# A change to a kernel

A Trainium2 kernel in raw Bass. Each change is traced through the code before it is run; then its result is given, and at the end why.

## The inputs

From the reference program:

~~~python
D_MODEL = 1024
BATCH = 1
SEQ = 256
DEPTH = 2
D_MIX = D_MODEL
HEAD_DIM = 64
A_HEADS = 6
A_DIM = A_HEADS * HEAD_DIM
IDX_HEADS = 4
IDX_DIM = 64
TOPK_MAX = 256
Q_BLOCK = 128
B_HEADS = 6
B_DK = 64
B_DV = 64
B_DIM = B_HEADS * B_DV
HGRN_CHUNK = 64
C_GROUPS = 4
C_DIM = D_MIX - A_DIM - B_DIM
C_GROUP_DIM = C_DIM // C_GROUPS
C_CHUNK = 128
ROPE_THETA = 10000.0
F_DENSE = 2816
N_EXPERTS = 8
TOP_K = 2
F_EXPERT = 3584
N_DENSE = (DEPTH + 1) // 2
N_MOE = DEPTH // 2
EPS = 1e-6
IN_WIDTHS = (A_DIM, HEAD_DIM, HEAD_DIM, IDX_HEADS * IDX_DIM, IDX_DIM, IDX_HEADS, B_HEADS * B_DK, B_HEADS * B_DK, B_HEADS * B_DV, B_HEADS * B_DV, 2 * C_DIM)
IN_DIM = sum(IN_WIDTHS)
NSA_HEADS = 6
NSA_KV_GROUPS = 2
NSA_REP = NSA_HEADS // NSA_KV_GROUPS
N_BRANCH = 3
CMP_LEN = 32
CMP_STRIDE = 16
CMP_HIDDEN = 2 * HEAD_DIM
SEL_BLOCK = 64
SEL_TOP_N = 16
WINDOW = 512
NSA_Q_BLOCK = 32
MLA_HEADS = 5
MLA_Q_RANK = 256
MLA_KV_RANK = 128
MLA_NOPE_DIM = 64
MLA_ROPE_DIM = 32
MLA_V_DIM = 64
def setup_inputs(seed=0):
    out = dict(first_inputs(seed))
    for name, value in second_inputs(seed + 1).items():
        if name != "x":
            out[name + "_2"] = value
    return out
def setup_inputs(seed=0):
    import zlib
    import numpy as np
    out = dict(_drawn_inputs(seed))
    spreads = {}
    factors = {'hgrn_out_norm': 5.238,
     'gmlp_vnorm_g': 7.005,
     'gmlp_vnorm_b': 5.12,
     'gmlp_b_s': 7.888,
     'ln1_gain_2': 2.981,
     'cmp_pos_k_2': 8.0,
     'cmp_pos_v_2': 11.847,
     'mla_q_norm_2': 8.0,
     'mla_kv_norm_2': 8.0,
     'ret_gn_gain_2': 6.437,
     'ln2_gain_2': 4.414}
    for name, (base, spread) in spreads.items():
        noise = np.random.default_rng([zlib.crc32(name.encode()), seed]).standard_normal(out[name].shape)
        drawn = base * np.exp(spread * noise) if base else spread * noise
        out[name] = __import__('jax').numpy.asarray(drawn.astype(out[name].dtype))
    for name, factor in factors.items():
        out[name] = (out[name] * factor).astype(out[name].dtype)
    return out
~~~

## The kernel

This version passes the check below. Parts that the changes do not touch are left out, as marked.

~~~python
from contextlib import ExitStack
import numpy as np
import concourse.bass as bass
from concourse import mybir
F32 = mybir.dt.float32
I32 = mybir.dt.int32
ALU = mybir.AluOpType
ACT = mybir.ActivationFunctionType
AX = mybir.AxisListType.X
P = 128
S = 256
D = 1024
# ... lines 13 to 19 left out
F_DENSE, F_EXPERT, D_FF, NE = 2816, 3584, 4096, 8
# ... lines 21 to 30 left out
    def add(name, a):
        a = np.asarray(a, np.float32)
        a = a.reshape(a.shape[0], -1)
        if a.shape[0] < P:
            a = np.concatenate([a, np.zeros((P - a.shape[0], a.shape[1]), np.float32)])
        CONST[name] = (sum(x.shape[1] for x in parts), a.shape[1])
        parts.append(a)
# ... lines 38 to 54 left out
    def rates(theta, dim, heads, at, width=P):
# ... lines 56 to 88 left out
    at = [0, 0, 0]
# ... lines 90 to 119 left out
    before = [("ada", 0, i) for i in range(4)]
    experts, after = [], []
# ... lines 122 to 157 left out
PLACE = {item: n for n, item in enumerate(BEFORE)}
# ... lines 159 to 162 left out
        self.known, self.names, self.last = known, {}, {}
    def up(self, engine, *name):
        self.last[engine] = self.last.get(engine, 0) + 1
        if name:
            assert (engine, *name) not in self.names, name
            self.names[(engine, *name)] = self.last[engine]
        return 1
    def at(self, engine, *name):
        if self.known is None:
            return 1
        return self.known[(engine, *name)]
    def now(self, engine):
        return self.last[engine]
def program(nc, given, out, known, stop=None, dumps=None):
    count = Counts(known)
    up, at, now = count.up, count.at, count.now
    with ExitStack() as ctx:
# ... lines 180 to 197 left out
        acc = ctx.enter_context(nc.psum_tensor("acc", [P, 4, 512], F32))
        wrk = ctx.enter_context(nc.psum_tensor("wrk", [P, 4, 512], F32))
# ... lines 200 to 219 left out
        freed_by_pe = sem("freed_by_pe")
        freed_by_dve = sem("freed_by_dve")
        pe_done, act_done = sem("pe_done"), sem("act_done")
        dve_done, pool_done = sem("dve_done"), sem("pool_done")
# ... lines 224 to 275 left out
        def slot_of(item):
            return ring[:, PLACE[item] % SLOTS, :]
# ... lines 278 to 282 left out
        def loads(item):
# ... lines 284 to 302 left out
            if kind in ("sgate", "srise"):
                n, first = P * d_pairs(item[1]), S * item[1]
# ... lines 305 to 384 left out
        def body_sync(sp):
# ... lines 386 to 400 left out
            if stop is None:
# ... lines 402 to 419 left out
                with sp.Fori(1, NE) as e:
                    which = sp.value_load(m_order[0:1, bass.ds(e, 1)], min_val=0, max_val=NE - 1)
# ... lines 422 to 437 left out
        ident, ones, headsum = K("ident"), K("ones"), K("headsum")
        rstd = mixT[:, 0, :]
        def settle(eng, name, s):
            eng.wait_ge(s, now(name))
# ... lines 442 to 530 left out
        def ada_vec_pe(pe, i, bank, bank_read):
# ... lines 532 to 540 left out
            for later in range(2):
                for q in range(4):
                    k = 2 * q + later
                    mm = pe.matmul(acc[32 * q:32 * q + 32, bank, :], weights[:, k, :], w[:, k, :], start=not later, stop=bool(later),
                                   skip_group_check=True)
# ... lines 546 to 551 left out
        def ada_sum_pe(pe, i, place, place_read):
# ... lines 553 to 555 left out
            for j in range(4):
                mm = pe.matmul(place[:, j:j + 1], part_sum[i % 2][:, j * P:(j + 1) * P], ones[:, 0:1], start=True, stop=True,
                               skip_group_check=True)
# ... lines 559 to 598 left out
        def ada_end_dve(dve, l, first, last):
            dve.wait_ge(pe_done, at("pe", "ada", 12 * l + last))
            a, b = 4 * first, 4 * last + 4
            dve.tensor_tensor(mods[:, l, a:b], ada_bank(12 * l + last)[:, a:b], columns("b_ada", 48 * l + a, b - a), ALU.add)\
               .then_inc(dve_done, up("dve", "mods", l, last))
# ... lines 604 to 629 left out
        def keep_busy_pe(pe, n, bank=acc):
# ... lines 631 to 662 left out
        def joint_norm_act(act, x_ready):
# ... lines 664 to 670 left out
            act.activation(first_spread, first_spread, ACT.Sqrt).then_inc(act_done, up("act", "first root"))
# ... lines 672 to 700 left out
        def project_pe(pe, tag, plan, i, bank, bank_read):
# ... lines 702 to 714 left out
            if i + 1 == len(plan) or plan[i + 1][1] != item:
                mm.then_inc(freed_by_pe, 1)
# ... lines 717 to 728 left out
        def project_act(act, tag, plan, i, bank):
            name, item, mode, cols, m, p0, places = plan[i]
            if i + 1 == len(plan) or plan[i + 1][1] != item:
                act.wait_ge(freed_by_pe, freeing(item))
# ... lines 733 to 777 left out
        def outproj_last_pe(pe, tag, item, h, ks):
# ... lines 779 to 785 left out
            mm.then_inc(freed_by_pe, 1)
        def residual_dve(dve, tag, gate_of, waits):
            for m in range(KD):
# ... lines 789 to 793 left out
                ins.then_inc(dve_done, up("dve", "residual", tag, m))
        def out_waits(tag, items):
            return [(freed_by_pe, freeing(items[m // 4])) if m % 4 >= 2 else (pe_done, at("pe", "out", tag, m | 1))
                    for m in range(KD)]
        Z = lambda o, *shape: carve(SCR, o, *shape)
# ... lines 799 to 820 left out
        def att_turn_pe(pe, tag, u, b):
# ... lines 822 to 830 left out
            mm.then_inc(pe_done, up("pe", "turned", tag, u))
# ... lines 832 to 914 left out
        def att_act(act, tag, branches, beside=lambda u: None):
            def exps(u, b):
                act.wait_ge(dve_done, at("dve", "masked", tag, u))
                if u >= 2:
                    act.wait_ge(pe_done, at("pe", "turned", tag, u - 2))
# ... lines 920 to 924 left out
            for u, b in enumerate(branches):
# ... lines 926 to 928 left out
                act.wait_ge(pe_done, at("pe", "turned", tag, u))
# ... lines 930 to 942 left out
        def plan1(l):
            items = [("in1", l, i) for i in range(len(IN1))]
# ... lines 945 to 1034 left out
        def gmlp_turn_pe(pe, l):
# ... lines 1036 to 1041 left out
            mm.then_inc(pe_done, up("pe", "ws turned", l))
        def gmlp_mix_pe(pe, l):
# ... lines 1044 to 1046 left out
            for j in range(2):
# ... lines 1048 to 1052 left out
                for p in range(2):
                    i, p0 = 2 * j + p, HD * p
                    mm = pe.matmul(acc[p0:p0 + HD, j, 0:S].rearrange("p (n t) -> p n t", n=2), ones[0:1, 0:HD],
                                   bs[:, i * P:(i + 1) * P].unsqueeze(1).broadcast_to([1, 2, P]), start=False, stop=True,
                                   skip_group_check=True)
                if j == 0:
                    mm.then_inc(pe_done, up("pe", "mixed", l, j))
                else:
                    mm.then_inc(freed_by_pe, 1)
# ... lines 1062 to 1084 left out
        def gmlp_turned_dve(dve, l):
            g_row, b_row, ws, bs, wsT = gmlp_parts(l)
            dve.wait_ge(pe_done, at("pe", "ws turned", l))
            dve.tensor_tensor(wsT, acc[:, 0, :].rearrange("p (g t) -> p g t", g=4),
                              K("upper").unsqueeze(1).broadcast_to([P, 4, P]), ALU.mult).then_inc(dve_done, up("dve", "wsT", l))
        def gmlp_out_dve(dve, l):
            for j in range(2):
                if j == 0:
                    dve.wait_ge(pe_done, at("pe", "mixed", l, 0))
                else:
                    dve.wait_ge(freed_by_pe, freeing(("gmlp", l)))
# ... lines 1096 to 1118 left out
        def turn_values_pe(pe, l):
# ... lines 1120 to 1123 left out
            mm.then_inc(pe_done, up("pe", "v turned", l))
# ... lines 1125 to 1135 left out
        def turn_keys_pe(pe, l):
# ... lines 1137 to 1141 left out
            mm.then_inc(pe_done, up("pe", "k turned", l))
        def kv_pe(pe, l, a):
# ... lines 1144 to 1150 left out
            for t in range(2):
                for turn in range(2):
                    for h in range(2):
                        r = HD * ((h + turn) % 2)
                        mm = pe.matmul(acc[HD * h:HD * h + HD, 2 + r // HD, S * t:S * t + S], r_kT[r:r + HD, 2 * a + t, HD * h:HD * h + HD],
                                       r_pick[4 * a + 2 * h + t][r:r + HD].rearrange("p b v -> p (b v)"), start=True, stop=True,
                                       skip_group_check=True)
# ... lines 1158 to 1181 left out
        def head_sums_pe(pe, l):
# ... lines 1183 to 1187 left out
            mm.then_inc(pe_done, up("pe", "o sums", l))
# ... lines 1189 to 1197 left out
        def turned_values_act(act, l):
            act.wait_ge(pe_done, at("pe", "v turned", l))
# ... lines 1200 to 1204 left out
        def turned_keys_act(act, l):
            act.wait_ge(pe_done, at("pe", "k turned", l))
# ... lines 1207 to 1288 left out
        def head_norm_dve(dve, l):
# ... lines 1290 to 1292 left out
            dve.wait_ge(pe_done, at("pe", "o sums", l))
# ... lines 1294 to 1315 left out
        PRODUCT = {1: wrk[:, 0, :], 2: wrk[:, 1, :], 5: wrk[:, 2, :], 6: acc[:, 0, :], 7: acc[:, 1, :], 3: acc[:, 2, :], 4: acc[:, 3, :]}
        UP_ORDER, LAST_ORDER = (1, 2, 5, 6, 7, 3, 4), (1, 6, 5, 7, 2, 4, 3)
# ... lines 1318 to 1340 left out
        def d_stationary(n):
            raw = d_blocks(n)
# ... lines 1343 to 1353 left out
        def dense_rise_pe(pe, n):
            stationary = d_stationary(n)
            moving = {1: hT[:, 0:4, 0:P], 2: hT[:, 4:8, 0:P], 3: token_sums[:, 3], 4: hT[:, 4:8, P:S],
# ... lines 1357 to 1372 left out
            mm.then_inc(freed_by_pe, 2)
        DENSE_TILES = DENSE_ACTS.rearrange("p h a s -> p (h a) s")
        DOWN_GROUPS = ffn_groups(F_DENSE)
        def dense_down_pe(pe, g):
            f, n = DOWN_GROUPS[g]
            last = g == len(DOWN_GROUPS) - 1
# ... lines 1379 to 1390 left out
            mm.then_inc(freed_by_pe, 1)
# ... lines 1392 to 1406 left out
        def dense_act(act):
            for n in range(D_RISES):
                w = P * d_pairs(d_unit(n))
                act.wait_ge(d_produced, 6 * n + 1)
                act.activation(d_kept[n % 2][:, 0:w], PRODUCT[1][:, 0:w], ACT.Copy).then_inc(d_first_kept, 1)
# ... lines 1412 to 1417 left out
        def d_weight_sums_dve(dve, n):
            raw = d_blocks(n)
# ... lines 1420 to 1422 left out
            for out_, a, b in ((t1, raw[0, 1], raw[0, 0]), (t3, raw[1, 1], raw[0, 1])):
                dve.tensor_tensor(out_, a, b, ALU.subtract).then_inc(d_first_sums, 1)
            for out_, a, b, wait in ((t2, raw[1, 1], t1, (d_first_sums, 2 * n + 1)), (t4, raw[1, 0], t2, (d_weight_sums, 2 * n + 1))):
                dve.wait_ge(*wait)
                dve.tensor_tensor(out_, a, b, ALU.subtract).then_inc(d_weight_sums, 1)
# ... lines 1428 to 1437 left out
        def d_combine_dve(dve, n):
# ... lines 1439 to 1444 left out
            first, v2, v3, v4 = split(d_kept[n % 2]), split(d_u2), split(d_u3), split(d_u4)
# ... lines 1446 to 1449 left out
            dve.tensor_tensor(z_(0, 0), p2, first, ALU.add).then_inc(d_combined, 1)
# ... lines 1451 to 1453 left out
            dve.tensor_tensor(v2, p6, first, ALU.add).then_inc(d_combined, 1)
            dve.wait_ge(d_combined, 7 * n + 2)
            dve.tensor_tensor(v4, p5, v2, ALU.add).then_inc(d_combined, 1)
            dve.wait_ge(d_produced, 6 * n + 5)
            dve.tensor_tensor(v3, p7, v2, ALU.add).then_inc(d_combined, 1)
            dve.wait_ge(d_combined, 7 * n + 4)
            dve.tensor_tensor(z_(1, 1), p5, v3, ALU.add).then_inc(d_combined, 1)
            dve.wait_ge(d_produced, 6 * n + 6)
            dve.tensor_tensor(z_(1, 0), p3, v4, ALU.add).then_inc(d_combined, 1)
            dve.wait_ge(freed_by_pe, freeing(d_room(n)))
            dve.tensor_tensor(z_(0, 1), p4, v3, ALU.add).then_inc(d_combined, 1)
# ... lines 1465 to 1472 left out
        def dense_dve(dve):
# ... lines 1474 to 1482 left out
            for m in range(KD):
                dve.wait_ge(*down_wait(m))
                dve.scalar_tensor_tensor(xT[:, m, :], accv[:, m, :], mods[:, 0, 40 + m:41 + m], xT[:, m, :], ALU.mult, ALU.add)\
                   .then_inc(dve_done, up("dve", "residual", ("ffn", 0), m))
# ... lines 1487 to 1576 left out
        def block1_pe(pe, l):
# ... lines 1578 to 1609 left out
            items = out_items("out1", l)
# ... lines 1611 to 1717 left out
        THIRTY = HD // 2
# ... lines 1719 to 1725 left out
        M_SIL, M_ACT, M_TURNED = Z(0, 768), Z(768, 768), Z(1536, 2, 768)
        L_SIL, L_ACT, L_TURNED = Z(9786, 512), Z(10298, 512), Z(10810, 2, 512)
# ... lines 1728 to 1753 left out
        def route_pe(pe):
            pe.wait_ge(*landing(("router",)))
            wr = slot_of(("router",))[:, 0:64].rearrange("p (k e) -> p k e", k=KD)
            for k in range(KD):
                pe.wait_ge(act_done, at("act", "h", ("ffn", 1), k))
                if k:
                    for t in range(2):
                        mm = pe.transpose(flat_acc[:, t * D + (k - 1) * P:t * D + k * P], hT[:, k - 1, t * P:(t + 1) * P], ident)
                    if k == 4:
                        mm.then_inc(pe_done, up("pe", "h half turned"))
# ... lines 1764 to 1766 left out
            mm.then_inc(freed_by_pe, 1)
            for t in range(2):
                mm = pe.transpose(flat_acc[:, t * D + 7 * P:t * D + 8 * P], hT[:, 7, t * P:(t + 1) * P], ident)
            mm.then_inc(pe_done, up("pe", "h turned"))
# ... lines 1771 to 1777 left out
        def route_act(act):
            by_token = flat_acc.rearrange("p (t d) -> p t d", t=2)
            act.wait_ge(pe_done, at("pe", "h half turned"))
# ... lines 1781 to 1784 left out
            act.wait_ge(pe_done, at("pe", "h turned"))
            act.activation(m_h[:, :, 512:D], by_token[:, :, 512:D], ACT.Copy).then_inc(act_done, up("act", "h tokens"))
        def route_dve(dve):
            dve.wait_ge(freed_by_pe, freeing(("router",)))
# ... lines 1789 to 1797 left out
                dve.tensor_tensor(m_cmp[2 + t], m_cmp[2 + t], K("before").rearrange("p (a b) -> p a b", a=NE), ALU.mult)\
# ... lines 1799 to 1850 left out
            dve.tensor_tensor(o_same, o_same, K("before").rearrange("p (a b) -> p a b", a=NE), ALU.mult).then_inc(ordered, 1)
# ... lines 1852 to 1884 left out
        def experts_any_pe(pe):
# ... lines 1886 to 1891 left out
            def rise(e, g, width):
# ... lines 1893 to 1895 left out
                for j in range(tiles_of(g)):
                    i = first_tile(g) + j
                    pe.wait_ge(ffn_act, e * UP_TILES + (base + i - 3))
                    for kind, lo in (("egate", 0), ("eup", S)):
# ... lines 1900 to 1906 left out
                        elif j == tiles_of(g) - 1:
                            mm.then_inc(freed_by_pe, len(expert_items(kind, g)))
                pe.wait_ge(ffn_act, e * UP_TILES + (base + first_tile(g) + tiles_of(g)))
                pe.transpose(wrk[:, 0, 0:P], ident, ident).then_inc(freed_by_pe, len(expert_items("eup", g)))
            def fall(e, g, blocks):
# ... lines 1912 to 1919 left out
                for item in expert_items("edown", g):
# ... lines 1921 to 1928 left out
                    mm.then_inc(freed_by_pe, 1)
# ... lines 1930 to 1959 left out
        def experts_any_act(act):
            n = len(EXPERT_GROUPS)
            def expert(e, blocks):
# ... lines 1963 to 1972 left out
                act.wait_ge(freed_by_pe, e * FREED + freeing(last_item("edown", n - 1)))
# ... lines 1974 to 1980 left out
        def experts_any_dve(dve):
# ... lines 1982 to 1986 left out
            def expert(e, blocks):
                width = blocks * P
                for i in range(UP_TILES):
                    g, j = i // 8, i % 8
                    if j == 0 and g >= 2:
                        dve.wait_ge(freed_by_pe, e * FREED + freeing(last_item("edown", g - 2)))
# ... lines 1993 to 2045 left out
        def experts_few_pe(pe):
            def arrive(e, item):
                at_ = PLACE[item]
                mine = (at_ - FIRST_EXPERT) // SLOTS + 1
                pe.wait_ge(landed[at_ % SLOTS], e * (16 * (len(EXPERTS) // SLOTS)) + (at_experts[at_ % SLOTS] + 16 * mine))
# ... lines 2051 to 2058 left out
            def rise(e, g):
                for kind, lo in (("egate", GATE_AT), ("eup", UP_AT)):
                    banks_read(e, g, kind)
                    for item in expert_items(kind, g):
# ... lines 2063 to 2068 left out
                        mm.then_inc(freed_by_pe, 1)
            def rise_light(e, g):
                n2, n4 = half_width(g), quarter_width(g)
                for kind, lo in (("egate", GATE_AT), ("eup", UP_AT)):
                    banks_read(e, g, kind)
                    for item in expert_items(kind, g):
# ... lines 2075 to 2082 left out
                        def quarters():
                            for k, at_ in item_ks(item):
                                for c in range(4):
                                    mm = pe.matmul(flat_wrk[quarter(c), lo + n2:lo + n2 + n4], hT[:, k, LIGHT:MIDDLE],
                                                   w[:, at_, c * n4:(c + 1) * n4], start=(k == 0 and n2 == 512), stop=(k == KD - 1),
                                                   skip_group_check=True)
# ... lines 2089 to 2097 left out
                        mm.then_inc(freed_by_pe, 1)
# ... lines 2099 to 2108 left out
            def fall(e, g):
                pe.wait_ge(light_ready, thin_slice(e, g) + 1)
                for item in expert_items("edown", g):
                    arrive(e, item)
                    w = expert_rows(item)
                    for h in range(2):
                        for j in range(4):
                            at_ = (4 * item[2] + j) * P
                            mm = pe.matmul(acc[:, h, :], H_TURNED[:, g % 2, at_:at_ + P], w[:, j, h * 512:(h + 1) * 512],
                                           start=(g == 0 and item[2] == 0 and j == 0), stop=(g == E_LAST and j == 3), skip_group_check=True)
                    mm.then_inc(freed_by_pe, 1)
            def fall_light(e, g):
                pe.wait_ge(light_ready, thin_slice(e, g) + 1)
                turned = (M_TURNED if middle(e) else L_TURNED)[:, g % 2, :]
                per_half, per_quarter = half_width(g) // P, quarter_width(g) // P
                for item in expert_items("edown", g):
                    arrive(e, item)
                    w = expert_rows(item)
                    def halves():
                        for j in range(4):
                            n = 4 * item[2] + j
                            at_ = (n % per_half) * P + (n // per_half) * HD
# ... lines 2131 to 2134 left out
                    def quarters():
                        for j in range(4):
                            n = 4 * item[2] + j
                            at_ = half_width(g) + (n % per_quarter) * P + (n // per_quarter) * THIRTY
# ... lines 2139 to 2150 left out
                    mm.then_inc(freed_by_pe, 1)
# ... lines 2152 to 2154 left out
            def scatter_half(e, half):
                if thin(e):
                    for i in range(2):
                        for d in range(2):
                            rows, at_ = rows_at(e, d), (2 * half + i) * P
# ... lines 2160 to 2163 left out
                        for d in range(2) if middle(e) else ():
                            rows, at_ = quarter(2 * d + half), 512 + i * P
# ... lines 2166 to 2169 left out
                else:
                    for i in range(4):
                        at_ = (4 * half + i) * P
# ... lines 2173 to 2218 left out
        def experts_few_act(act):
            def tokens(e):
# ... lines 2221 to 2233 left out
            def slices(e):
                for g in range(E_LAST + 1):
# ... lines 2236 to 2239 left out
                    turned, n = held_by(e)[2], thin_width(e, g)
                    act.activation(turned[:, g % 2, 0:n], flat_wrk[:, UP_AT:UP_AT + n], ACT.Copy).then_inc(light_ready, 1)
# ... lines 2242 to 2252 left out
        def experts_few_dve(dve):
# ... lines 2254 to 2268 left out
            def share(e, half):
# ... lines 2270 to 2309 left out
        def experts_pe(pe):
            pe.wait_ge(act_done, at("act", "h tokens"))
# ... lines 2312 to 2322 left out
        def experts_end_dve(dve):
# ... lines 2324 to 2328 left out
            for m in (0, 1, 4, 5, 2, 3, 6, 7):
                dve.wait_ge(last_share, 2 if m % 4 < 2 else 4)
                dve.scalar_tensor_tensor(xT[:, m, :], accv[:, m, :], mods[:, 1, 40 + m:41 + m], xT[:, m, :], ALU.mult, ALU.add)\
                   .then_inc(dve_done, up("dve", "residual", ("ffn", 1), m))
# ... lines 2333 to 2343 left out
        def plan2(l):
            items = [("in2", l, i) for i in range(len(IN2))]
# ... lines 2346 to 2350 left out
            def rows(name, i, c, n, place, func=ACT.Copy):
                return [(f"{name}{t}", items[i], f"t{t}", cols(i, c, n), n, 0, [(place[:, t, 0:n], func, 1.0)]) for t in range(2)]
# ... lines 2353 to 2408 left out
        def cmp_act(act, l):
            act.wait_ge(freed_by_pe, freeing(("cmp", l)))
            act.activation(n_kcT[:, 0:15], wrk[:, 1, 0:15], ACT.Copy).then_inc(act_done, up("act"))
            act.activation(n_vcT[0:15, :], wrk[0:15, 2, 0:P], ACT.Copy).then_inc(act_done, up("act", "compressed", l))
        def cmp_hidden_pe(pe, l):
            w1 = slot_of(("cmp", l)).rearrange("p (a j h) -> p a j h", a=2, j=16)
            pe.wait_ge(*landing(("cmp", l)))
            pe.wait_ge(dve_done, at("dve", "blocks", l))
            for turn in range(4):
                for a in range(2):
                    for q in range(4):
                        j = 4 * turn + q
                        mm = pe.matmul(wrk[32 * q:32 * q + 32, a, 0:P], n_blk[:, a, j, :], w1[:, a, j, :], start=(turn == 0), stop=(turn == 3),
                                       skip_group_check=True)
# ... lines 2423 to 2428 left out
        def cmp_out_pe(pe, l):
            w2 = slot_of(("mla", l))[:, 1600:1728]
            pe.wait_ge(*landing(("mla", l)))
            pe.wait_ge(act_done, at("act", "hidden", l))
            for g_ in range(2):
                mm = pe.matmul(wrk[HD * g_:HD * g_ + HD, 1, 0:15], w2[:, 0:HD], n_hid[:, 0, 15 * g_:15 * g_ + 15], start=True, stop=True)
            for g_ in range(2):
                mm = pe.matmul(wrk[0:15, 2, HD * g_:HD * g_ + HD], n_hid[:, 1, 15 * g_:15 * g_ + 15], w2[:, HD:P], start=True, stop=True)
            mm.then_inc(freed_by_pe, 1)
        def mla_entries(l):
            s = slot_of(("mla", l))
# ... lines 2440 to 2451 left out
        def latent_sums_pe(pe, l, bank, bank_read):
# ... lines 2453 to 2456 left out
            pe.matmul(acc[:, bank, S:2 * S], ones, l_tmp3[:, 2, :], start=True, stop=True).then_inc(pe_done, up("pe", "latent sums", l))
# ... lines 2458 to 2461 left out
        def latent_sums_dve(dve, l, bank):
            dve.wait_ge(pe_done, at("pe", "latent sums", l))
# ... lines 2464 to 2478 left out
        STEPS_FIRST = ("p nq0", "p nq1", "p nq2", "p nkc", "p nvc", "p nks", "r nkc", "p nvs0", "p nvs1", "r nks", "p nkw",
                       "r nq0", "p nvw0", "r nq1", "p nvw1", "r nkw", "p ng0", "r nq2", "p ng1", "p cq0", "p cq1")
        BESIDE = (("p ckv", "p kpe"), ("p rq0", "sums"), ("p rq1", "r kpe"), ("p rq2", "r rq0"), ("p rk0", "r rq1"),
# ... lines 2482 to 2491 left out
        def step_read(l, n):
# ... lines 2493 to 2497 left out
            if kind == "sums":
                return dve_done, at("dve", "latent mean squares", l)
            return dve_done, at("dve", "rope", rope_step(l, name)[0], name)
        def step_pe(pe, l, n):
# ... lines 2502 to 2506 left out
            elif kind == "r":
                tag, i, entry, ready = rope_step(l, name)
                rope_tile_pe(pe, tag, entry, bank, bank_read, ready)
            elif kind == "sums":
                latent_sums_pe(pe, l, bank, bank_read)
            else:
# ... lines 2513 to 2518 left out
                if name == entries[-1][0]:
                    mm.then_inc(freed_by_pe, 1)
                else:
                    mm.then_inc(pe_done, up("pe", "mla", l, name))
        def step_act(act, l, n):
# ... lines 2524 to 2527 left out
            elif kind == "m":
                entries = mla_entries(l)
                _, m, width, parts, place = [entry for entry in entries if entry[0] == name][0]
                if name == entries[-1][0]:
                    act.wait_ge(freed_by_pe, freeing(("mla", l)))
# ... lines 2533 to 2535 left out
        def step_dve(dve, l, n):
# ... lines 2537 to 2540 left out
            elif kind == "sums":
                latent_sums_dve(dve, l, 2 + n % 2)
        def steps_beside(u):
            first = len(STEPS_FIRST) + sum(len(steps) for steps in BESIDE[:u])
            return range(first, first + len(BESIDE[u])) if u < len(BESIDE) else ()
        def branches2(l):
            out = []
            for i, br, g_ in [(i, br, g_) for i in range(3) for br in range(3) for g_ in range(2)]:
# ... lines 2549 to 2557 left out
                out.append(dict(q=q, k=k, v=v, mask=K("cmp_hide") if br == 0 else K("causal"), kind="cmp" if br == 0 else "causal",
                                scale=float(HD) ** -0.5, gate=lambda t, c=3 * h + br: n_gate[:, t, c:c + 1], first=br == 0,
                                last=br == 2, head=2 * i + g_, p0=HD * (h % 2), place=mixT[HD * (h % 2):HD * (h % 2) + HD, h // 2, :],
# ... lines 2561 to 2563 left out
            for h in range(5):
                p0 = HD * (h % 2)
                out.append(dict(q=l_q[0:96, h, :], k=l_k[0:96, h, :], v=lambda t, h=h: l_v[:, t, HD * h:HD * h + HD],
                                mask=K("causal"), kind="causal", scale=96.0 ** -0.5, gate=None, first=True, last=True, p0=p0, head=6 + h,
# ... lines 2568 to 2576 left out
        def ret_pe(pe, l):
# ... lines 2578 to 2592 left out
            def values(heads):
# ... lines 2594 to 2597 left out
                for part in range(2):
                    for h in heads:
                        j, p0 = ret_at(h)
                        v, a = t_v[:, part, HD * h:HD * h + HD], t_a[h % 4]
                        if part == 0:
                            pe.matmul(acc[p0:p0 + HD, j, 0:S], v, a[:, 0:S], start=True, stop=False, skip_group_check=True)
                        else:
                            pe.matmul(acc[p0:p0 + HD, j, P:S], v, a[:, S:384], start=False, stop=True, skip_group_check=True)\
# ... lines 2606 to 2616 left out
            items = out_items("out2", l)
            outproj_first_pe(pe, items[1], 1, (2, 3), ATTENDED2)
            pe.wait_ge(act_done, at("act", "ret o", l))
            head_sums(t_q, "ret means")
            outproj_first_pe(pe, items[0], 0, (0, 1), ATTENDED2)
            pe.wait_ge(act_done, at("act", "ret squares", l))
            head_sums(t_k, "ret variances")
            outproj_first_pe(pe, items[0], 0, (2, 3), ATTENDED2)
            outproj_first_pe(pe, items[1], 1, (0, 1), ATTENDED2)
# ... lines 2626 to 2635 left out
        def ret_dve(dve, l):
            decay = slot_of(("decay", l))[:, 0:5 * 384].rearrange("p (h n) -> p h n", h=5)
# ... lines 2638 to 2650 left out
            for i, (rows, tiles, sums) in enumerate(parts):
                dve.scalar_tensor_tensor(t_q[rows, tiles, :], sums, -1.0 / HD, t_q[rows, tiles, :], ALU.mult, ALU.add)\
                   .then_inc(dve_done, up("dve", "ret centred", l) if i else up("dve"))
            dve.wait_ge(pe_done, at("pe", "ret variances", l))
            for i, (rows, tiles, sums) in enumerate(parts):
                dve.tensor_scalar(t_k[rows, tiles, :], sums, 1.0 / HD, EPS, ALU.mult, ALU.add)\
                   .then_inc(dve_done, up("dve", "ret spreads", l) if i else up("dve"))
            dve.wait_ge(act_done, at("act", "ret roots", l))
            for rows, tiles, sums in parts:
                dve.reciprocal(t_k[rows, tiles, :], t_k[rows, tiles, :]).then_inc(dve_done, up("dve"))
            settle(dve, "dve", dve_done)
            for rows, tiles, sums in parts:
# ... lines 2663 to 2675 left out
            root_act(act, at("dve", "mean square", tag), ("root", tag), late_rstd)
        def late_norm_pe(pe, tag):
            for k in range(KD):
                pe.wait_ge(act_done, at("act", "squares", tag, k))
                mm = pe.matmul(wrk[:, 3, 0:S], ones, late_squares[:, k, :], start=(k == 0), stop=(k == KD - 1))
            mm.then_inc(pe_done, up("pe", "sum of squares", tag))
        def late_norm_dve(dve, tag):
            dve.wait_ge(pe_done, at("pe", "sum of squares", tag))
            dve.tensor_scalar(late_rstd, wrk[:, 3, 0:S], 1.0 / D, EPS, ALU.mult, ALU.add).then_inc(dve_done, up("dve", "mean square", tag))
            inverse_root_dve(dve, ("root", tag), late_rstd)
            settle(dve, "dve", dve_done)
        N_UP = D_FF // 512
        ALL_ACTS = Z(0, 32, S)
        A4 = ALL_ACTS.rearrange("p (h a) s -> p h a s", h=2)
        z_sums = Z(8448, 2, 4, S)
        z_flat = Z(8448, 2, 1024)
# ... lines 2692 to 2697 stand in the diff
            kind, l, i = mlp_item(l, n)
            return kind + "room", l, i
        def up_blocks(l, i):
# ... lines 2701 to 2711 stand in the diff
            return PRODUCT[x][:, 0:S]
        def weights_at(l, n, i):
            return 4 * (2 * N_UP * l + n) + i
        def combined_at(l, i):
            return 7 * (N_UP * l + i)
        def produced_at(l, i, o):
            return 6 * (N_UP * l + i) + o + 1
        def rise_fast_pe(pe, l, i):
            item = ("sup", l, i)
            raw = up_blocks(l, i)
            ts = {n: weight_sum(l, i, n) for n in (1, 2, 3, 4)}
            stationary = {1: raw[0, 0], 2: raw[1, 0], 3: raw[1, 1], 4: ts[4], 5: ts[1], 6: ts[2], 7: ts[3]}
            moving = {1: hT[:, 0:4, 0:P], 2: hT[:, 4:8, 0:P], 3: token_sums[:, 3], 4: hT[:, 4:8, P:S],
                      5: token_sums[:, 0], 6: token_sums[:, 1], 7: token_sums[:, 2]}
            pe.wait_ge(*landing(item))
            for o, x in enumerate(UP_ORDER):
# ... lines 2728 to 2733 left out
                if x == 4:
                    pe.wait_ge(weights_summed, weights_at(l, i, 4))
                if i == 0 and x in (3, 5, 6):
                    pe.wait_ge(tokens_summed, 4 * l + {5: 1, 6: 3, 3: 4}[x])
                for t in range(2):
                    for k in range(4):
                        if i == 0 and t == 0 and x in (1, 2):
                            pe.wait_ge(act_done, at("act", "h", ("mlp", l), k if x == 1 else 4 + k))
                        mm = pe.matmul(up_region(x)[:, t * P:(t + 1) * P], stationary[x][:, k, t * P:(t + 1) * P], moving[x][:, k, :],
                                       start=(k == 0), stop=(k == 3), skip_group_check=True)
                if o < 6:
                    mm.then_inc(produced, 1)
            mm.then_inc(freed_by_pe, 2)
        def fall_fast_pe(pe, l, i):
            raw = down_blocks(l, i)
# ... lines 2749 to 2757 stand in the diff
            for x in LAST_ORDER if last else UP_ORDER:
                if x == 5:
                    pe.wait_ge(weights_summed, weights_at(l, n, 1))
                    pe.wait_ge(acts_summed, 4 * (N_UP * l + i) + 1)
                if x == 6:
                    pe.wait_ge(weights_summed, weights_at(l, n, 3))
                    pe.wait_ge(acts_summed, 4 * (N_UP * l + i) + 3)
                if x == 3:
                    pe.wait_ge(acts_summed, 4 * (N_UP * l + i) + 4)
                if x == 4:
                    pe.wait_ge(weights_summed, weights_at(l, n, 4))
# ... lines 2769 to 2780 stand in the diff
            for i in range(N_UP):
                fall_fast_pe(pe, l, i)
        def fallen_at(l, x):
            return 6 * l + LAST_ORDER.index(x) + 1
        def mlp_act(act, l):
            def square(i):
                act.wait_ge(z_ready, N_UP * l + i + 1)
                act.activation(A4[:, :, 2 * i:2 * i + 2, :], z_sums[:, i % 2].rearrange("p (h t) s -> p h t s", h=2), ACT.Square).then_inc(squared, 1)
            for i in range(N_UP):
                act.wait_ge(produced, produced_at(l, i, 0))
                act.activation(kept[:, i % 2, :], up_region(1), ACT.Copy).then_inc(first_kept, 1)
                if i:
                    square(i - 1)
            square(N_UP - 1)
            act.wait_ge(fallen, fallen_at(l, 1))
            act.activation(kept, PRODUCT[1].rearrange("p (a s) -> p a s", a=2), ACT.Copy).then_inc(first_kept, 1)
        def weight_sums_dve(dve, l, n):
            room = mlp_room(l, n)
            raw = up_blocks(l, n) if n < N_UP else down_blocks(l, n - N_UP)
# ... lines 2800 to 2802 left out
            if n < N_UP:
# ... lines 2804 to 2806 left out
            for out_, a, b, wait in ((t1, raw[0, 1], raw[0, 0], 0), (t3, raw[1, 1], raw[0, 1], 0), (t2, raw[1, 1], t1, 1), (t4, raw[1, 0], t2, 3)):
                if wait:
                    dve.wait_ge(weights_summed, weights_at(l, n, wait))
                for part in parts:
                    ins = dve.tensor_tensor(part(out_), part(a), part(b), ALU.subtract)
                ins.then_inc(weights_summed, 1)
        def token_sums_dve(dve, l):
            s1, s2, s3, s4 = (token_sums[:, i] for i in range(4))
            for k in (3, 7):
                dve.wait_ge(act_done, at("act", "h", ("mlp", l), k))
# ... lines 2817 to 2822 left out
        def act_sums_dve(dve, l, i):
            s1, s2, s3, s4 = (act_sums(i)[:, j] for j in range(4))
            low, high = (A4[:, h, 2 * i:2 * i + 2, :] for h in range(2))
            dve.wait_ge(squared, N_UP * l + (N_UP - 1 + i if i < 2 else i + 1))
            if i >= 2:
                dve.wait_ge(freed_by_pe, freeing(mlp_room(l, N_UP + i - 2)))
            base = 4 * (N_UP * l + i)
            dve.tensor_tensor(s1, low[:, :, P:S], high[:, :, P:S], ALU.add).then_inc(acts_summed, 1)
            dve.tensor_tensor(s3, low[:, :, 0:P], low[:, :, P:S], ALU.subtract).then_inc(acts_summed, 1)
            dve.wait_ge(acts_summed, base + 1)
            dve.tensor_tensor(s2, s1, low[:, :, 0:P], ALU.subtract).then_inc(acts_summed, 1)
            dve.wait_ge(acts_summed, base + 3)
            dve.tensor_tensor(s4, high[:, :, 0:P], s2, ALU.subtract).then_inc(acts_summed, 1)
        def combine_dve(dve, l, i):
# ... lines 2837 to 2840 left out
            p2, p5, p6, p7, p3, p4 = (two(up_region(x)) for x in UP_ORDER[1:])
            own = combined_at(l, i)
            first = two(kept[:, i % 2, :])
            v2, v3, v4 = two(u2), two(u3), two(u4)
            dve.wait_ge(first_kept, (N_UP + 1) * l + i + 1)
            if i >= 2:
                dve.wait_ge(squared, N_UP * l + i - 1)
            dve.wait_ge(produced, produced_at(l, i, 1))
            dve.tensor_tensor(z_(0, 0), p2, first, ALU.add).then_inc(combined, 1)
            dve.wait_ge(produced, produced_at(l, i, 3))
            dve.tensor_tensor(v2, p6, first, ALU.add).then_inc(combined, 1)
            dve.wait_ge(combined, own + 2)
            dve.tensor_tensor(v4, p5, v2, ALU.add).then_inc(combined, 1)
            dve.wait_ge(produced, produced_at(l, i, 4))
            dve.tensor_tensor(v3, p7, v2, ALU.add).then_inc(combined, 1)
            dve.wait_ge(combined, own + 4)
            dve.tensor_tensor(z_(1, 1), p5, v3, ALU.add).then_inc(combined, 1)
            dve.wait_ge(produced, produced_at(l, i, 5))
            dve.tensor_tensor(z_(1, 0), p3, v4, ALU.add).then_inc(combined, 1)
            dve.wait_ge(freed_by_pe, freeing(mlp_room(l, i)))
            dve.tensor_tensor(z_(0, 1), p4, v3, ALU.add).then_inc(combined, 1)
            dve.wait_ge(combined, own + 7)
            z = z_sums[:, i % 2]
            dve.scalar_tensor_tensor(z, z, 0.0, late_rstd.unsqueeze(1).broadcast_to([P, 4, S]), ALU.max, ALU.mult).then_inc(z_ready, 1)
        def mlp_end_dve(dve, l):
# ... lines 2866 to 2901 stand in the diff
                if i == N_UP - 1:
                    act_sums_dve(dve, l, 0)
                combine_dve(dve, l, i)
            for i in range(N_UP - 1):
                weight_sums_dve(dve, l, N_UP + 1 + i)
                act_sums_dve(dve, l, i + 1)
            mlp_end_dve(dve, l)
        def vec_cols(name, l):
            return lambda k: column(name, 8 * l + k)
        LATENTS_AT, SHARED_KEY_AT = 0, 11
        assert STEPS[-1] == "m mv1" and "p rg2" in STEPS[:steps_beside(SHARED_KEY_AT)[0]]
        def block2_pe(pe, l):
            tag = ("2", l)
            if l:
                norm_pe(pe, ("ln1", l))
            else:
# ... lines 2918 to 2933 left out
            late_norm_pe(pe, ("mlp", l))
            mlp_pe(pe, l)
        def block2_act(act, l):
            tag = ("2", l)
            if l:
                gained_norm_act(act, ("ln1", l), residual_of(("mlp", 0)))
# ... lines 2940 to 2961 left out
            late_norm_act(act, ("mlp", l), residual_of(("out2", l)), vec_cols("ln2_gain_2", l))
            mlp_act(act, l)
        def block2_dve(dve, l):
# ... lines 2965 to 2985 left out
            late_norm_dve(dve, ("mlp", l))
# ... lines 2987 to 2990 left out
        def end_act(act):
            x_ready = residual_of(("mlp", 1))
# ... lines 2993 to 3004 left out
        def end_pe(pe):
# ... lines 3006 to 3009 left out
            mm.then_inc(pe_done, up("pe", "end sums"))
            for t in range(2):
                for k in range(KD):
                    mm = pe.transpose(flat_acc[:, t * D + k * P:t * D + (k + 1) * P], hT[:, k, t * P:(t + 1) * P], ident)
                mm.then_inc(pe_done, up("pe", "result", t))
        def end_dve(dve):
            dve.wait_ge(pe_done, at("pe", "end sums"))
# ... lines 3017 to 3083 left out
def written(known, arrays, bacc):
    nc = bacc.Bacc("TRN2", target_bir_lowering=False, num_devices=1)
    given = {}
    for name, a in arrays.items():
# ... lines 3088 to 3090 left out
def kernel(**inputs):
# ... lines 3092 to 3097 left out
    r = _run(nc, [{f"in_{name}_dram": a for name, a in arrays.items()}], core_ids=[0])
    return r.results[0]["out_0_dram"]
~~~

## The check

Each version is built for the chip and then run in the instruction-level simulator with its race detector on. The run must end, and the outputs must be finite and agree with the reference within bounds. A version can fail by a data race, a semaphore race, a deadlock, NaN or inf, wrong values, a read of memory that it has not written, or a refusal by the build. The simulator fills memory that was never written with NaN and refuses most reads of bytes that still belong to an earlier tile. The race detector takes semaphore waits and drains, with what follows from them, as order. Queue order serves between TensorE's matmuls and transposes, except in the row-tile case below; on another engine it does not order a compute instruction's write after an earlier compute instruction's read, whatever the distance. It also counts as data races, when nothing orders them, two engines on one PSUM bank and 32-partition quadrant, reads included; two matmuls from different row tiles of one tiling mode into one bank and quadrant; and two Pool instructions in which different Q7 cores both read or both write the same 16 partitions, the cores being counted from each operand's start partition. A wait on an engine's compute instruction covers its earlier compute instructions. Most reads of SBUF or PSUM bytes last written under another tensor's name are refused, padding included.

## Change 1, to the kernel above

~~~diff
--- before.py
+++ after.py
@@ -2692,6 +2692,8 @@
         kept = Z(10496, 2, S)
         u2, u3, u4 = (Z(11008 + S * i, S) for i in range(3))
         w2, w3, w4 = (Z(11008 + 512 * i, 512) for i in range(3))
+        SHARE = {"11": z_flat[:, 0, 0:512], "22": z_flat[:, 0, 512:1024], "21": w3, "12": w4}
+        SHARE_TURNED = {"22": wrk[:, 3, :], "11": PRODUCT[1], "21": PRODUCT[6], "12": PRODUCT[7]}
         def mlp_item(l, n):
             return ("sup", l, n) if n < N_UP else ("sdown", l, n - N_UP)
         def mlp_room(l, n):
@@ -2701,11 +2703,11 @@
             v = slot_of(("sup", l, i)).rearrange("p (k h c) -> p k h c", k=KD, h=2)
             return {(a, b): v[:, 4 * a:4 * a + 4, b, :] for a in range(2) for b in range(2)}
         def down_blocks(l, i):
-            v = slot_of(("sdown", l, i)).rearrange("p (h t b m x) -> p h t b m x", h=2, t=2, b=2, m=4)
+            v = slot_of(("sdown", l, i)).rearrange("p (h t b c) -> p h t b c", h=2, t=2, b=2)
             return {(a, b): v[:, a, :, b] for a in range(2) for b in range(2)}
         def weight_sum(l, n, i):
             v = slot_of(mlp_room(l, n))[:, (i - 1) * 1024:i * 1024]
-            return v.rearrange("p (k c) -> p k c", k=4) if n < N_UP else v.rearrange("p (t m x) -> p t m x", t=2, m=4)
+            return v.rearrange("p (k c) -> p k c", k=4) if n < N_UP else v.rearrange("p (t c) -> p t c", t=2)
         def act_sums(i):
             return z_flat[:, i % 2, :].rearrange("p (s t x) -> p s t x", s=4, t=2)
         def up_region(x):
@@ -2749,9 +2751,9 @@
             n = N_UP + i
             ts = {j: weight_sum(l, n, j) for j in (1, 2, 3, 4)}
             sums = act_sums(i)
-            stationary = {1: raw[0, 0], 2: raw[1, 0], 3: raw[1, 1], 4: ts[4], 5: ts[1], 6: ts[2], 7: ts[3]}
+            moving = {1: raw[0, 0], 2: raw[1, 0], 3: raw[1, 1], 4: ts[4], 5: ts[1], 6: ts[2], 7: ts[3]}
             low, high = (A4[:, h, 2 * i:2 * i + 2, :] for h in range(2))
-            moving = {1: low[:, :, 0:P], 2: high[:, :, 0:P], 3: sums[:, 3], 4: high[:, :, P:S], 5: sums[:, 0], 6: sums[:, 1], 7: sums[:, 2]}
+            tokens = {1: low[:, :, 0:P], 2: high[:, :, 0:P], 3: sums[:, 3], 4: high[:, :, P:S], 5: sums[:, 0], 6: sums[:, 1], 7: sums[:, 2]}
             last = i == N_UP - 1
             pe.wait_ge(*landing(("sdown", l, i)))
             pe.wait_ge(squared, N_UP * l + i + 1)
@@ -2769,12 +2771,29 @@
                 if i == 0:
                     pe.wait_ge(combined, combined_at(l, N_UP - 1) + LAST_READ[x])
                 for t in range(2):
-                    for m in range(4):
-                        mm = pe.matmul(PRODUCT[x][:, m * P:(m + 1) * P], stationary[x][:, t, m, :], moving[x][:, t, :],
-                                       start=(i == 0 and t == 0 and m == 0), stop=(last and t == 1), skip_group_check=True)
-                if last and x != LAST_ORDER[-1]:
+                    mm = pe.matmul(PRODUCT[x], tokens[x][:, t, :], moving[x][:, t, :],
+                                   start=(i == 0 and t == 0), stop=(last and t == 1), skip_group_check=True)
+                if last and x == LAST_ORDER[-1]:
+                    mm.then_inc(freed_by_pe, 2)
+                elif last:
                     mm.then_inc(fallen, 1)
-            mm.then_inc(freed_by_pe, 2)
+                if last and x == 4:
+                    turn_share_pe(pe, l, "22")
+                    turn_share_pe(pe, l, "11")
+                    turn_share_pe(pe, l, "21")
+            if last:
+                turn_share_pe(pe, l, "12")
+            else:
+                mm.then_inc(freed_by_pe, 2)
+        def turn_share_pe(pe, l, which):
+            for j in range(4):
+                if which != "12" or j % 2 == 0:
+                    pe.wait_ge(dve_done, at("dve", "share", l, which, j // 2 if which == "12" else 0))
+                mm = pe.transpose(SHARE_TURNED[which][:, j * P:(j + 1) * P], SHARE[which][:, j * P:(j + 1) * P], ident)
+                if which == "12" and j % 2:
+                    mm.then_inc(pe_done, up("pe", "share turned", l, which, j // 2))
+            if which != "12":
+                mm.then_inc(pe_done, up("pe", "share turned", l, which))
         def mlp_pe(pe, l):
             for i in range(N_UP):
                 rise_fast_pe(pe, l, i)
@@ -2866,36 +2885,39 @@
             def four(v):
                 return v.rearrange("p (m x) -> p m x", m=4)
             x11, x21, x12, x22 = (xT[:, 4 * b:4 * b + 4, tok * P:(tok + 1) * P] for b in range(2) for tok in range(2))
-            p = {x: four(PRODUCT[x]) for x in UP_ORDER}
-            first = four(kept.rearrange("p a s -> p (a s)"))
-            v2, v3, v4 = (four(v) for v in (w2, w3, w4))
-            def add(out_, a, b):
-                dve.tensor_tensor(out_, a, b, ALU.add).then_inc(dve_done, up("dve"))
+            p = PRODUCT
+            first = kept.rearrange("p a s -> p (a s)")
+            turned = {which: four(v) for which, v in SHARE_TURNED.items()}
+            def add(out_, a, b, *name):
+                dve.tensor_tensor(out_, a, b, ALU.add).then_inc(dve_done, up("dve", *name))
             dve.wait_ge(first_kept, (N_UP + 1) * l + N_UP + 1)
-            add(x11, first, x11)
             dve.wait_ge(fallen, fallen_at(l, 6))
-            add(v2, p[6], first)
+            add(w2, p[6], first)
             settle(dve, "dve", dve_done)
             dve.wait_ge(fallen, fallen_at(l, 5))
-            add(v4, p[5], v2)
-            add(x22, p[5], x22)
-            settle(dve, "dve", dve_done)
-            add(x12, v4, x12)
+            add(w4, p[5], w2)
             dve.wait_ge(fallen, fallen_at(l, 7))
-            add(v3, p[7], v2)
-            settle(dve, "dve", dve_done)
-            add(x21, v3, x21)
-            add(x22, v3, x22)
+            add(w3, p[7], w2)
+            settle(dve, "dve", dve_done)
+            add(SHARE["22"], p[5], w3, "share", l, "22", 0)
             dve.wait_ge(fallen, fallen_at(l, 2))
-            add(x11, p[2], x11)
-            settle(dve, "dve", dve_done)
+            add(SHARE["11"], p[2], first, "share", l, "11", 0)
             dve.wait_ge(fallen, fallen_at(l, 4))
+            add(w3, p[4], w3, "share", l, "21", 0)
+            dve.wait_ge(pe_done, at("pe", "share turned", l, "22"))
+            add(x22, turned["22"], x22)
+            dve.wait_ge(pe_done, at("pe", "share turned", l, "11"))
+            add(x11, turned["11"], x11)
+            dve.wait_ge(pe_done, at("pe", "share turned", l, "21"))
             for j in range(4):
-                dve.tensor_tensor(x21[:, j, :], p[4][:, j, :], x21[:, j, :], ALU.add).then_inc(dve_done, up("dve", "residual", ("mlp", l), j))
+                add(x21[:, j, :], turned["21"][:, j, :], x21[:, j, :], "residual", ("mlp", l), j)
             dve.wait_ge(freed_by_pe, freeing(mlp_room(l, 2 * N_UP - 1)))
+            for j in range(2):
+                add(w4[:, j * S:(j + 1) * S], p[3][:, j * S:(j + 1) * S], w4[:, j * S:(j + 1) * S], "share", l, "12", j)
             for j in range(4):
-                dve.tensor_tensor(x12[:, j, :], p[3][:, j, :], x12[:, j, :], ALU.add)\
-                   .then_inc(dve_done, up("dve", "residual", ("mlp", l), 4 + j))
+                if j % 2 == 0:
+                    dve.wait_ge(pe_done, at("pe", "share turned", l, "12", j // 2))
+                add(x12[:, j, :], turned["12"][:, j, :], x12[:, j, :], "residual", ("mlp", l), 4 + j)
         def mlp_dve(dve, l):
             for i in range(N_UP):
                 weight_sums_dve(dve, l, i + 1)
~~~

### Trace

1. Hunks in order.
- Hunk 1: adds `SHARE` ("11" and "22" in `z_flat[:, 0]`, "21" = `w3`, "12" = `w4`) and `SHARE_TURNED` ("22" `wrk` bank 3, "11" `wrk` 0, "21" `acc` 0, "12" `acc` 1).
- Hunk 2: `down_blocks` and `weight_sum` lose the m/x split and keep `c`.
- Hunk 3: the down product's operands swap; `tokens` becomes stationary.
- Hunk 4: one 512-wide matmul per `t`; `freed_by_pe`/`fallen` move; `turn_share_pe` is new, with `dve_done` waits and `pe_done` counts.
- Hunk 5: `mlp_end_dve` forms shares token-major and adds the turned shares to `xT`.

2. Shapes. `(h t b c)` with h=t=b=2 and a 4096-wide slot gives c=512, the old m·x = 4·128. `weight_sum` takes 1024 = 2·512. `tokens[x][:, t, :]` is [128, 128] and `moving[x][:, t, :]` is [128, 512], so the output is [tokens, 512], one bank. That is the transpose of the old product. The subtraction lines in `weight_sums_dve` are elementwise; the `parts` for down items are left out and cannot be checked.

3. Accumulation flags. At i=0, t=0 each product has `start` once, and t=1 and i=1..7 accumulate. Before, `start` was set once per bank at m=0. The Trainium skill's PSUM page says a first matmul clears the whole bank's bits over its quadrants; with one group per bank, nothing else is lost.

4. Algebra. Old: x11 += p1+p2; x22 += p5+v3; x12 += v4+p3; x21 += v3+p4, with v2=p6+p1, v4=p5+v2, v3=p7+v2. New: share 22 = p5+w3, share 11 = p2+first, share 21 = p4+w3, share 12 = w4+p3. Same sums. `turned` viewed as (m x) gives feature on partition and token in x, matching each `xT` block. Values agree.

5. Do the counts and names close? `LAST_ORDER` = 1, 6, 5, 7, 2, 4, 3. At i=7 `fallen` rises for the first six and `freed_by_pe` by 2 at x=3; at i<7 the final `else` gives 2. So 2 per item, as before. Names: DVE makes "share" 22, 11, 21 with index 0, and 12 with 0 and 1; PE asks `j // 2` for "12" and 0 otherwise. PE makes "share turned" 12/0 and 12/1, both asked. All match.

6. Could PE and DVE wait in a ring? PE issues x=1, 6, 5, 7, 2, 4 before its first share wait. DVE reaches share 21 on `fallen` 1..6 and `first_kept`. Then PE turns three shares and runs x=3; DVE waits for turned 21, then for the freeing at x=3. PE then needs share 12/0, which DVE makes before it waits on 12/0 turned. No cycle.

7. Is `z_flat[:, 0]` free for shares 22 and 11? It held `act_sums(6)`; i=7 uses `z_flat[:, 1]`. The share writes follow waits on `fallen` from i=7 matmuls, which cover PE's i=6 reads. The DVE writes and reads of those sums were counted in `acts_summed`, which PE waited for. Closed. `w3` and `w4` lie above `z_flat` and `kept`, at 11520 and 12032; of the buffers defined beside them only `u4` overlaps, in part of `w3`, and PE has waited on `combined` before the falls.

8. Is `w3` safe through its uses? `add(w3, p[7], w2)` is followed by `settle`, so share 22 reads finished data. Then: `add(SHARE["22"], p[5], w3, ...)`, wait `fallen` 2, `add(SHARE["11"], p[2], first, ...)`, wait `fallen` 4, `add(w3, p[4], w3, "share", l, "21", 0)`. The last overwrites `w3`, which share 22 read two DVE instructions earlier. Does a wait order them? `fallen_at(l, 4)` is raised by the x=4 matmul, and `turn_share_pe(pe, l, "22")`, the first PE line that waits on share 22, comes after that matmul. The x=2 matmul depends on no share either. The removed code had a `settle` before this place; the new one has none. Queue order on VectorE does not count for a write after an earlier read, whatever the distance. This is an unordered pair on every schedule.

9. Bank conflicts for turned 22, 11, 21. `wrk` 3 was last read by `late_norm_dve`, long before by DVE order and its waits. `wrk` 0 was copied by ScalarE (`first_kept`), which DVE awaits before share 11, which PE awaits. `acc` 0 is last read by `add(w2, p[6], first)`, before share 21. While DVE reads these three banks, PE works elsewhere: turned 22 is read from `wrk` 3 as PE writes `wrk` 0, `acc` 0 and then `acc` 2. These hold.

10. Turned 12 puts all four transposes in `acc` bank 1. PE: wait share 12/0, transposes j=0, 1, raise `pe_done`, wait share 12/1, transposes j=2, 3 into the same bank. DVE issues share 12/0 and 12/1 back to back, then waits for turned 12/0 and reads `turned["12"][:, 0, :]` and `[:, 1, :]`. Does anything hold PE's j=2 until those reads end? Its only wait is share 12/1, made before the reads. Does anything hold the reads until j=3 ends? The 12/1 wait stands at j=2 of the DVE loop, after two reads. So PE writes and DVE reads one bank, all four quadrants, unordered. The columns differ, but the PSUM page's rule is per bank and quadrant, not per address.

11. Remaining reads. `w4` for share 12: its first write precedes share 21 on DVE, and the turned-21 wait covers it. x22 and x11 are written before the residual names 0..3 and 4..7, and those counts cover earlier DVE instructions. Share 12/1 touches other columns than PE's reads of 12/0, so SBUF is clean there.

12. Weighing. Values, shapes, counts and progress all hold. Two unordered pairs remain: share 21's overwrite of `w3` against share 22's read, met first, and the PE transposes j=2, 3 against DVE reads of `acc` bank 1. Both belong to the race class and neither depends on hidden lines. The forecast is a data race.

Verdict before the run: it fails with a data race (chance of passing: 4 in 100).

### Result

The version failed with a data race.

~~~text
PsumBankConflict: PSUM bank conflict (core 0): DVE READ(acc) and the earlier PE WRITE(acc) both use PSUM bank 1, partitions 0-31, and nothing orders them: the earlier instruction is PE instruction #6214 and engine DVE is only synchronized with PE instructions through #6212.
Prior Instruction I-11656 :  PE Matmult out=[dt.float32@acc_set+896:[[2048, 128], [1, 128]]] in=[dt.float32@const_set:[[1709, 128], [1, 128]], dt.float32@scratch_set+12416:[[13200, 128], [1, 128]]] start_tensor_calc=True stop_tensor_calc=True is_transpose=True tile_size=(128, 128) tile_position=(0, 0)  update:S[pe_done]++1
Current Instruction I-16522 : DVE TensorTensor wait:S[pe_done]>=348 out=[dt.float32@xT_set+1024:[[2048, 128], [1, 128]]] in=[dt.float32@acc_set+512:[[2048, 128], [1, 128]], dt.float32@xT_set+1024:[[2048, 128], [1, 128]]] op=AluOpType.add  update:S[dve_done]++1
~~~

## Trying a fix

Step 10: `acc_set+896` is its j=3 transpose, `acc_set+512` DVE's first `turned["12"]` read, and `pe_done>=348` the 12/0 count, so awaiting 12/1 first cures it. Step 8's `w3` overwrite also lacks a wait; share 22's count supplies one.

~~~diff
--- before.py
+++ after.py
@@ -2904,4 +2904,5 @@
             add(SHARE["11"], p[2], first, "share", l, "11", 0)
             dve.wait_ge(fallen, fallen_at(l, 4))
+            dve.wait_ge(dve_done, at("dve", "share", l, "22", 0))
             add(w3, p[4], w3, "share", l, "21", 0)
             dve.wait_ge(pe_done, at("pe", "share turned", l, "22"))
@@ -2916,6 +2917,6 @@
                 add(w4[:, j * S:(j + 1) * S], p[3][:, j * S:(j + 1) * S], w4[:, j * S:(j + 1) * S], "share", l, "12", j)
             for j in range(4):
-                if j % 2 == 0:
-                    dve.wait_ge(pe_done, at("pe", "share turned", l, "12", j // 2))
+                if j == 0:
+                    dve.wait_ge(pe_done, at("pe", "share turned", l, "12", 1))
                 add(x12[:, j, :], turned["12"][:, j, :], x12[:, j, :], "residual", ("mlp", l), 4 + j)
         def mlp_dve(dve, l):
~~~

All four transposes into `acc` bank 1 now finish before DVE reads it, and share 22 finishes before `w3` is overwritten. No count changes. Both share 12 writes precede the new wait, so no ring forms. The risk left is a later PE write, in left-out lines, into bank 1 while DVE still reads the last share, where formerly `acc` bank 2 was read last. A pass is likely. Chance of passing: 80 in 100.

The patched version passed the check.

The run confirms that awaiting 12/1 orders every transpose into `acc` bank 1 before DVE's reads. The patch cures that fault but gives up the overlap of `x12`'s first two additions with transposes j=2, 3; the 12/0 count now serves no wait. The added wait on share 22 was not tested alone, so its need is unproven. The patched version was not run on a chip.

## Why change 1 failed

The check and the Trainium skill's PSUM page keep engines apart by bank and quadrant, so disjoint columns do not help. Before the change no transposes stood here: DVE read `p[3]` only after the last matmul's `freed_by_pe`.

By that page, a run on a chip would be harmed if the two accesses overlap in time: it does not arbitrate, raises `PSUM_COLLISION` and may return wrong data.

The trace in hindsight. The forecast was right. Step 10 decided it. Step 12's "met first" holds for the order in which DVE issues the `w3` overwrite and the reported read, but not for the report, which names `acc` bank 1. Step 8's "an unordered pair on every schedule" is not borne out by a report. The waits on `fallen` for x=2 and x=4 do not, in the printed lines, cover the share 22 read, so why that run reported nothing for the pair stays open. The patched version orders it, so its pass does not decide whether the check would refuse the pair alone. Step 2 left the `parts` for down items unseen; the pass settles that for the check.

To carry over. When a PSUM result is handed to VectorE or ScalarE in halves, check whether the producer's wait for the second half also covers the consumer's reads of the first. If it does not, put the halves in different banks or quadrants, let the producer wait for those reads, or let the consumer wait for both halves, since disjoint columns of one bank and quadrant still collide.
